# A change to a kernel

A Trainium2 kernel in Tile. Each change is traced through the code before it is run; then its result is given, and at the end why.

## The inputs

From the reference program:

~~~python
D_MODEL = 1024
BATCH = 1
SEQ = 1024
DEPTH = 1
MEM_LEN = 256
EPS = 1e-6
GLA_HEADS = 4
GLA_DK = 64
GLA_DV = 128
GLA_RANK = 16
GLA_TAU = 16.0
GLA_CHUNK = 64
SWA_HEADS = 8
SWA_KV_HEADS = 2
SWA_DH = 64
WINDOW = 128
REL_BUCKETS = 32
REL_MAX_DIST = 128
CROSS_HEADS = 4
CROSS_DH = D_MODEL // CROSS_HEADS
D_FF = 2816
CONV_WIDTH = 3
GLA_KW = GLA_HEADS * GLA_DK
GLA_VW = GLA_HEADS * GLA_DV
SWA_QW = SWA_HEADS * SWA_DH
SWA_KVW = SWA_KV_HEADS * SWA_DH
D_MIX = GLA_VW + SWA_QW
IN_SPLITS = (GLA_KW, GLA_KW, GLA_VW, GLA_VW, GLA_RANK, SWA_QW, SWA_KVW, SWA_KVW)
D_IN = 2320
kernel_name = "hybrid_gla_swa_parallel_heads"
_drawn_inputs = setup_inputs
def setup_inputs(seed: int = 0) -> dict:
    key = jax.random.key(seed)
    ks = jax.random.split(key, 24)
    f32 = jnp.float32
    def nrm(k, shape, scale):
        return jax.random.normal(k, shape, f32) * scale
    def gain(k, shape):
        return 1.0 + 0.02 * jax.random.normal(k, shape, f32)
    return {
        "x": nrm(ks[0], (BATCH, SEQ, D_MODEL), 1.0),
        "mem": nrm(ks[1], (BATCH, MEM_LEN, D_MODEL), 1.0),
        "norm_mix": gain(ks[2], (DEPTH, D_MODEL)),
        "w_in": nrm(ks[3], (DEPTH, D_MODEL, D_IN), D_MODEL ** -0.5),
        "w_alpha": nrm(ks[4], (DEPTH, GLA_RANK, GLA_KW), GLA_RANK ** -0.5),
        "b_alpha": nrm(ks[5], (DEPTH, GLA_KW), 0.1),
        "gla_gain": gain(ks[6], (DEPTH, GLA_DV)),
        "rel_bias": nrm(ks[7], (REL_BUCKETS, SWA_HEADS), 0.5),
        "sinks": nrm(ks[8], (DEPTH, SWA_HEADS), 0.5),
        "w_out": nrm(ks[9], (DEPTH, D_MIX, D_MODEL), D_MIX ** -0.5),
        "norm_cross": gain(ks[10], (DEPTH, D_MODEL)),
        "norm_mem": gain(ks[11], (DEPTH, D_MODEL)),
        "w_q_c": nrm(ks[12], (DEPTH, D_MODEL, D_MODEL), D_MODEL ** -0.5),
        "w_k_c": nrm(ks[13], (DEPTH, D_MODEL, D_MODEL), D_MODEL ** -0.5),
        "w_v_c": nrm(ks[14], (DEPTH, D_MODEL, D_MODEL), D_MODEL ** -0.5),
        "w_o_c": nrm(ks[15], (DEPTH, D_MODEL, D_MODEL), D_MODEL ** -0.5),
        "norm_ffn": gain(ks[16], (DEPTH, D_MODEL)),
        "w_up": nrm(ks[17], (DEPTH, D_MODEL, 2 * D_FF), D_MODEL ** -0.5),
        "conv_w": nrm(ks[18], (DEPTH, CONV_WIDTH, 2 * D_FF), CONV_WIDTH ** -0.5),
        "conv_b": nrm(ks[19], (DEPTH, 2 * D_FF), 0.01),
        "w_down": nrm(ks[20], (DEPTH, D_FF, D_MODEL), D_FF ** -0.5),
        "norm_final": gain(ks[21], (D_MODEL,)),
    }
def setup_inputs(seed=0):
    import zlib
    import numpy as np
    out = dict(_drawn_inputs(seed))
    spreads = {}
    factors = {'norm_mix': 3.032,
     'b_alpha': 2.792,
     'gla_gain': 6.208,
     'sinks': 28.939,
     'norm_cross': 8.0,
     'norm_mem': 8.0,
     'norm_ffn': 12.017,
     'conv_b': 24.029,
     'norm_final': 7.523}
    for name, (base, spread) in spreads.items():
        noise = np.random.default_rng([zlib.crc32(name.encode()), seed]).standard_normal(out[name].shape)
        drawn = base * np.exp(spread * noise) if base else spread * noise
        out[name] = __import__('jax').numpy.asarray(drawn.astype(out[name].dtype))
    for name, factor in factors.items():
        out[name] = (out[name] * factor).astype(out[name].dtype)
    return out
~~~

## The kernel

This version passes the check below. Parts that the changes do not touch are left out, as marked.

~~~python
import itertools
import math
from contextlib import ExitStack, contextmanager
import numpy as np
import concourse.bass as bass
import concourse.tile as tile
from concourse import mybir
from concourse.masks import make_identity
F32 = mybir.dt.float32
F32R = mybir.dt.float32r
BF16 = mybir.dt.bfloat16
I32 = mybir.dt.int32
# ... lines 13 to 15 left out
DRAM = bass.MemoryType.DRAM
P = 128
T = 1024
D = 1024
NT = T // P
NK = D // P
MEM = 256
# ... lines 23 to 26 left out
NREL = 383
# ... lines 28 to 44 left out
class Layer:
    def __init__(self, ctx, tc, a, out):
        self.tc, self.nc, self.a, self.out = tc, tc.nc, a, out
        e = ctx.enter_context
        self.const = e(tc.tile_pool(name="const", bufs=1))
        self.tiny = e(tc.tile_pool(name="tiny", bufs=3))
        self.dram = e(tc.tile_pool(name="dram", bufs=1, space=DRAM))
# ... lines 52 to 56 left out
    def pool(self, name, side="left"):
        with self.tc.tile_pool(name=name, bufs=1, side=side, reuse_waits="tile") as p:
            yield lambda tag, shape=(P, T), dt=F32, bufs=1: p.tile(list(shape), dt, name=self.name(tag), tag=tag,
                                                                  bufs=bufs)
    def wslot(self, s, shape=(P, NK, P)):
        return self.wnew("w", shape, F32R, NW)
    def stage(self, shape=(P, NK, P)):
        return self.wnew("st", shape, F32, 3)
    def small(self, s, shape, dt=F32, bufs=3):
        return self.tiny.tile(list(shape), dt, name=self.name(s), tag=s, bufs=bufs)
# ... lines 67 to 69 left out
    def banks(self, **roles):
        with self.tc.tile_pool(name=self.name("psum"), bufs=1, space=PSUM, reuse_waits="tile") as self.psum:
            self.roles = roles
            yield
    def bank(self, role):
        return self.psum.tile([P, 512], F32, name=self.name("ps" + role), tag=role, bufs=self.roles[role])
    def split(self, src, hi, lo, gain=None):
        nc = self.nc
        if gain is None:
            h = nc.scalar.copy(out=hi, in_=src)
            l = nc.vector.tensor_tensor(out=lo, in0=src, in1=hi.bitcast(F32), op=ALU.subtract)
        else:
            h = nc.scalar.mul(out=hi, in_=src, mul=gain)
            l = nc.vector.scalar_tensor_tensor(out=lo, in0=src, scalar=gain, in1=hi.bitcast(F32),
                                               op0=ALU.mult, op1=ALU.subtract)
        return h, l
    def load(self, pieces, shape=(P, NK, P), alloc=None, parts=1, gains=None):
        st = self.fetch(pieces, shape)
# ... lines 88 to 91 left out
        hi, lo = alloc("wh", shape), alloc("wl", shape)
# ... lines 93 to 96 left out
    def fetch(self, pieces, shape=(P, NK, P)):
        st = self.stage(shape)
        for dst, src in pieces:
# ... lines 100 to 104 left out
    def load_cols(self, w, c0, gains=None):
        return self.load(self.columns(w, c0), gains=gains)
    def mm3(self, out, lh, ll, rh, rl, start, stop):
        mm = self.nc.tensor.matmul
        mm(out, lhsT=lh, rhs=rh, start=start, stop=False)
        mm(out, lhsT=lh, rhs=rl, start=False, stop=False)
        mm(out, lhsT=ll, rhs=rh, start=False, stop=stop)
    def proj_t(self, w, act, evac, order=range(NK), role="F"):
        hi, lo = w
        order = list(order)
        for h in range(2):
            ps = self.bank(role)
            for k in order:
                xh, xl = act(k, h)
                self.mm3(ps, hi[:, k], lo[:, k], xh, xl, k == order[0], k == order[-1])
            evac(slice(512 * h, 512 * h + 512), ps)
# ... lines 121 to 145 left out
    def broadcast_rows(self, cols, bc, halves=(0, 1), role="O"):
# ... lines 147 to 154 left out
        ps = self.bank("O")
# ... lines 156 to 158 left out
        sl = slice(4 * half, 4 * half + 4)
        self.rsqrt(r[:, sl], ps[:, sl], D, 4)
    def rstd_of_sum(self, sq):
        nc = self.nc
        ps = self.bank("O")
        for i in range(NT):
            nc.tensor.matmul(ps[:, i:i + 1], lhsT=sq[:, i * P:(i + 1) * P], rhs=self.ones[:, 0:1],
                             start=True, stop=True)
        r = self.small("rstd", [P, NT])
        self.rsqrt(r, ps[:, :NT], D, NT)
        return r
# ... lines 170 to 175 left out
        self.ident = const.tile([P, P], F32, name="ident")
# ... lines 177 to 189 left out
        at = 0
        for nm, src, n in group:
# ... lines 192 to 194 left out
        ps = self.bank("O")
# ... lines 196 to 210 left out
    def v(self, nm, i=0):
        c = self.col[nm] + i
        return self.vec[:, c:c + 1]
# ... lines 214 to 220 left out
        ps = self.bank("O")
# ... lines 222 to 224 left out
        line = self.dram.tile([8, NREL], F32, name="line")
# ... lines 226 to 231 left out
        src = skew[:, 127:127 + P * (NREL - 1)].rearrange("h (q i) -> q h i", i=NREL - 1)
        self.bias = [new("bias", [P, 4, 256], bufs=2) for _ in range(2)]
# ... lines 234 to 237 left out
        ps = self.bank("O")
# ... lines 239 to 263 left out
        parts = [[new("wg", [P, 3, MEM], F32R, 8) for _ in range(2)] for _ in range(3)]
# ... lines 265 to 278 left out
        k_d = self.k_d = self.dram.tile([4, P, T], F32, name="k_d")
        v_d = self.v_d = self.dram.tile([4, P, T], F32, name="v_d")
        wv = a["w_v_c"][0].rearrange("(kt p) c -> p kt c", p=P)
        weights, banks, keys = {}, [], []
# ... lines 283 to 340 left out
        for k, (hi, lo) in enumerate(self.x):
# ... lines 342 to 361 left out
    def row_tile(self, i, weights, evac, role="F"):
        n, hs, ls = weights
        ps = self.bank(role)
        tk = slice(i * P, (i + 1) * P)
# ... lines 366 to 373 left out
        def evac(i, ps):
            r = self.rstd[:, i:i + 1]
            nc.scalar.mul(out=self.ga[:, i], in_=ps[:, 0:16], mul=r)
            for d, c in ((self.sv, 16), (self.gva, 144)):
                nc.vector.tensor_scalar(out=d[:, i], in0=ps[:, c:c + P], scalar1=r, scalar2=None, op0=ALU.mult)
# ... lines 379 to 394 left out
        st = [load_weights(0, 3), load_weights(3, 6)]
# ... lines 396 to 404 left out
        def transposed(i, k):
            tk = slice(i * P, (i + 1) * P)
            ps = self.bank("S").rearrange("p (k t) -> p k t", k=4)
            for q in range(4):
                nc.tensor.transpose(ps[:, q], xr[i][:, (k + q) * P:(k + q + 1) * P], self.ident)
            self.split(ps, xh[:, k:k + 4, tk], xl[:, k:k + 4, tk])
# ... lines 411 to 419 left out
        with self.tc.manual_schedule(engines={e.PE, e.DVE, e.Activation}):
# ... lines 421 to 448 left out
        def evac(i, ps):
            self.nc.vector.tensor_scalar(out=self.gvb[i // 2][:, i % 2], in0=ps[:, :n],
                                         scalar1=self.rstd[:, i:i + 1], scalar2=None, op0=ALU.mult)
        ps = [self.bank(r) for r in "FFS"]
# ... lines 453 to 470 left out
        for _ in self.cols_parts(t, w, scale):
# ... lines 472 to 474 left out
        hi, lo = w
# ... lines 476 to 487 left out
        first = [self.load_cols(w, 256, self.mix_gains(0, NK))]
# ... lines 489 to 505 left out
        self.sq = []
# ... lines 507 to 519 left out
        nc.scalar.copy(out=wal, in_=wf)
# ... lines 521 to 527 left out
        at = new("prob", [96, T], F32R, 4)
        halves = [slice(0, 512), slice(512, 1024)]
# ... lines 530 to 573 left out
        nc.scalar.copy(out=self.ke[:, g].rearrange("p i c -> p (i c)"), in_=pk)
# ... lines 575 to 623 left out
        with self.tc.manual_schedule(engines={mybir.EngineType.DVE, mybir.EngineType.Activation}):
# ... lines 625 to 697 left out
        ps = [self.bank("S").rearrange("p (q t v) -> p q t v", q=2, t=2) for _ in range(2)]
# ... lines 699 to 706 left out
    def gla_states(self, i, state, ps, new, between=None):
# ... lines 708 to 735 left out
    def gla_products(self, i, states):
        mm = self.nc.tensor.matmul
        po = [self.bank("F").rearrange("p (n v) -> p n v", n=4) for _ in range(2)]
        for q in range(2):
            for t in range(2):
                for p in range(2):
                    first = q == t == 0
                    mm(po[p][:, 2 * q + t], lhsT=self.att2[:, p, 2 * q + t], rhs=self.gla_v(i + q, 2 * t + p),
                       start=first, stop=False, skip_group_check=not first)
        for q in range(2):
            for t in range(2):
                for c, p in ((0, 0), (1, 1), (0, 1), (1, 0)):
                    pr = slice(64 * p, 64 * p + 64)
# ... lines 749 to 752 left out
    def gla_norm(self, po, new, after=None):
        nc = self.nc
        ssq = self.small("gssq", [P, 8])
        for p in range(2):
            sq = new("lse", [P, 512], bufs=2).rearrange("p (n v) -> p n v", n=4)
# ... lines 758 to 771 left out
    def gla_gated(self, i, o, new):
        nc = self.nc
        tk = slice(i * P, (i + 2) * P)
        gated = []
        for u in range(2):
            pt = self.bank("S").rearrange("p (t q) -> p t q", t=2)
# ... lines 778 to 786 left out
    def gla_split(self, i, gated):
        sl = slice((i % 4) * P, (i % 4 + 2) * P)
        for u in range(2):
            hi, lo = self.og[u][i // 4]
            self.split(gated[u], hi[:, :, sl], lo[:, :, sl])
    def swa(self, new, fill):
        nc = self.nc
        self.ow_d = self.dram.tile([2, 2, 2, P, T], F32, name="ow_d")
        with self.tc.manual_schedule(engines={mybir.EngineType.PE}):
            probs, last = self.swa_softmax(0, new)
            for b in range(NT):
                done = probs
                if b < NT - 1:
                    probs, last = self.swa_softmax(b + 1, new)
# ... lines 801 to 809 left out
    def swa_softmax(self, b, new):
# ... lines 811 to 814 left out
        ps = [[self.bank("S").rearrange("p (t k) -> p t k", t=2) for _ in range(2)] for _ in range(2)]
        for u in range(2):
            for t in range(2):
                for g in range(2):
                    pr = slice(64 * g, 64 * g + 64)
                    nc.tensor.matmul(ps[u][g][:, t, :nk], lhsT=self.sq[2 * u + t][pr, q], rhs=self.sk[pr, k0:k0 + nk],
                                     start=True, stop=True)
        probs = []
        for u in range(2):
            prob = new("prob", [P, 4, 256], bufs=4)
            mx = self.small("mx", [P, 4])
# ... lines 826 to 837 left out
            den = self.small("den", [P, 4])
            for n in range(4):
                last = nc.scalar.activation(out=prob[:, n, :nk], in_=prob[:, n, :nk], func=AF.Exp,
                                            bias=nm[:, n:n + 1], accum_out=den[:, n:n + 1])
# ... lines 842 to 850 left out
        return probs, last
    def swa_transposed(self, b, probs, new):
        nc = self.nc
        out = []
        for j in range(self.swa_keys(b)[1] // P):
            for g in range(2):
                pp = self.bank("S").rearrange("p (n q) -> p n q", n=4)
                for u in range(2):
                    for t in range(2):
                        nc.tensor.transpose(pp[:, 2 * u + t], probs[u][:, 2 * g + t, j * P:(j + 1) * P], self.ident)
                pts = new("pts", [P, 512], bufs=9)
                nc.scalar.copy(out=pts, in_=pp.rearrange("p n q -> p (n q)"))
                out.append(pts)
        return out
    def swa_values(self, b, pts, new):
# ... lines 866 to 868 left out
        po = self.bank("O")
        for j in range(nb):
            for g in range(2):
                nc.tensor.matmul(po[64 * g:64 * g + 64], lhsT=self.sv[:, k0 // P + j, 64 * g:64 * g + 64],
                                 rhs=pts[2 * j + g], start=j == 0, stop=j == nb - 1)
        ow = [new("pts", [P, 512], F32R, 9) for _ in range(2)]
        self.split(po, *ow)
        for s, t in enumerate(ow):
            for u in range(2):
                dst = self.ow_d[s, u, b // 4].rearrange("p (t q) -> p t q", t=2)[:, :, (b % 4) * P:(b % 4 + 1) * P]
                src = t[:, 256 * u:256 * u + 256].bitcast(F32).rearrange("p (t q) -> p t q", t=2)
                nc.gpsimd.dma_start(out=dst, in_=src)
    def swa_mix(self):
        for h in range(2):
            for u in range(2):
                hi, lo = (self.xnew("x", [P, 2, 512], F32R, 16) for _ in range(2))
                for t in range(2):
                    self.mix[4 + 2 * u + t, h] = (hi[:, t], lo[:, t])
# ... lines 887 to 940 stand in the diff
                return tuple(hcnew("act0", [P, 2, 512], F32R, 8) for _ in range(2))
            if n == "s3" or (n, q) in (("a22", 0), ("s2", 0)):
# ... lines 943 to 958 stand in the diff
                split("a21", q, x0, t1)
                yield
            for q in (0, 2):
                split("a11", q, x0, t0)
                yield
            split("a12", 0, x1, t0)
            yield
            split("a22", 0, x1, t1)
            yield
            for q in (0, 2):
                sums(q, a21, a11, a21, sub)
                split("s3", q, x0, t1)
                yield
            sums(0, a21, a22, a21, sub)
            sums(0, a22, a21, a11, add)
            yield
            split("s2", 0, x0, t1)
            yield
            sums(0, a12, a12, a21, sub)
            split("s4", 0, x1, t0)
            yield
        def middle():
            split("a12", 2, x1, t0)
            yield
        def late():
            split("a22", 2, x1, t1)
            yield
            sums(2, a21, a22, a21, sub)
            sums(2, a22, a21, a11, add)
            yield
            split("s2", 2, x0, t1)
            sums(2, a12, a12, a21, sub)
            yield
            split("s1", 0, x1, t1)
            split("s1", 2, x1, t1)
            yield
# ... lines 995 to 1073 stand in the diff
        for step in range(2):
            with self.tc.issue_after(marks[0].ins), self.tc.issue_after(marks[1].ins):
                w = next(weights)
            for _ in range(2 if step == 0 else 3):
                next(late, None)
        return w
    def out_weights(self, j, new):
        def room(tag, shape, dt, bufs):
            return new("pt", [P, 2, 512], F32R, 4).rearrange("p a c -> p (a c)").rearrange("p (k c) -> p k c", c=P)
        def halves():
            t = room(None, None, None, None)
            return iter((t[:, 0:4], t[:, 4:8]))
        return self.block_weights(self.a["w_o_c"][0], 2 * j * P, (2 * j + 1) * P, room, halves, j == 1)
    def out_add(self, x, sl, ps, tmp):
        nc = self.nc
        nc.vector.tensor_tensor(out=x, in0=ps, in1=x, op=ALU.add)
        if sl.start not in self.started:
            self.started.append(sl.start)
            nc.scalar.activation(out=self.ss[:, sl], in_=x, func=AF.Square)
        else:
            sq = tmp("sq", [P, 512], bufs=1)
            nc.scalar.activation(out=sq, in_=x, func=AF.Square)
            nc.vector.tensor_tensor(out=self.ss[:, sl], in0=self.ss[:, sl], in1=sq, op=ALU.add)
    def out_tiles(self, o8):
        for _ in range(2):
            self.h2.append(o8("o8", bufs=8))
            self.nc.sync.dma_start(out=self.h2[-1], in_=self.h1_d[len(self.h2) - 1])
# ... lines 1101 to 1107 stand in the diff
                banks[c, h] = self.bank("F")
            (wh, wl), act = w[c], self.wo[f"a{h + 1}{kh + 1}"]
            for q in range(4):
                self.mm3(banks[c, h], wh[:, 4 * kh + q], wl[:, 4 * kh + q], *act[q], kh == q == 0, kh == 1 and q == 3)
# ... lines 1112 to 1118 stand in the diff
        product(1, 1, 1)
        yield
    def out_pair(self, j, weights, h, tmp, role, order, between):
        nc = self.nc
        tt, mm = nc.vector.tensor_tensor, nc.tensor.matmul
        b11, b21, b22, w1, w2, w3, w4 = weights
        left = dict(zip("1234567", (b11, b21, b22, w4, w1, w2, w3)))
        right = dict(zip("1234567", (self.wo[n] for n in ("a11", "a12", "s4", "a22", "s1", "s2", "s3"))))
        banks = [self.bank(role) for _ in range(3)]
        at = dict(zip(order, (0, 1, 0, 2, 0, 2, 0) if j == 1 else (0, 1, 2, 0, 1, 2, 0)))
        t0, t1 = slice(0, 512), slice(512, 1024)
        v1, u2, s5 = (tmp("c", [P, 512], bufs=3) for _ in range(3))
        def product(n):
            ps = banks[at[n]]
            new = n in "1456"
            for q in range(4):
                for i, (l, r) in enumerate(((0, 0), (0, 1), (1, 0))):
                    mm(ps, lhsT=left[n][l][:, q], rhs=right[n][q][r], start=new and q == 0 and i == 0,
                       stop=new and q == 3 and i == 2, skip_group_check=not new)
            return ps
        def out(i, sl, ps, u=None):
            if u is not None:
                tt(out=u, in0=ps, in1=u, op=ALU.add)
                ps = u
            self.out_add(h[i][:, sl], sl, ps, tmp)
        for n in order:
            ps = product(n)
            if n == "1":
                nc.scalar.copy(out=v1, in_=ps)
            elif n == "2":
                out(0, t0, ps)
            elif n == "3":
                out(1, t0, ps, u2)
            elif n == "5":
                nc.scalar.copy(out=s5, in_=ps)
            elif n == "6":
# ... lines 1155 to 1165 left out
        ps = self.bank("T")
# ... lines 1167 to 1170 left out
        nc.scalar.copy(out=t, in_=ps)
        nc.gpsimd.dma_start(out=self.h2_d[4 * half:4 * half + 4, :, tile * P:(tile + 1) * P].rearrange("i p c -> p i c"),
                            in_=t)
    def cross_out(self, new, tmp, o8, weights, bc):
# ... lines 1175 to 1184 left out
        def turn(j, which):
            hi, lo = (new("q", [P, 2, 512], F32R, 8) for _ in range(2)) if which[0] == 0 else u.pop()
# ... lines 1187 to 1212 left out
        for j in range(1, last + 1):
# ... lines 1214 to 1218 left out
            if j == last - 1:
                weights = [weights, self.plain_weights(0)]
                weights, plain = weights
        turn(last, (1,))
        banks = [self.bank("F") for _ in range(2)]
# ... lines 1224 to 1228 left out
        for k in range(NK):
            hi, lo = u[k // 2]
# ... lines 1231 to 1234 left out
    def ffn_norm(self, anew, hcnew, bc):
        self.ab = {}
        for h, kh in ((1, 0), (1, 1), (0, 0), (0, 1)):
            sl = slice(512 * h, 512 * h + 512)
            if (h, kh) == (1, 0):
                parts = [self.act_part(hcnew, 1) for _ in range(2)]
# ... lines 1241 to 1250 left out
    def ffn_sums(self):
        tt = self.nc.vector.tensor_tensor
        t0, t1 = slice(0, 512), slice(512, 1024)
        self.s = [[] for _ in range(4)]
        for q in range(4):
            x0, x1 = self.h2[q], self.h2[4 + q]
# ... lines 1257 to 1262 left out
    def ffn_split_sums(self, hcnew, which):
        for n, half in which:
            parts = [self.act_part(hcnew, half) for _ in range(2)]
# ... lines 1266 to 1271 left out
    def up_plain(self, w, new, us=None):
        done = us is not None
        us = us or [new("uy", bufs=4) for _ in range(2)]
        for h in range(done, 2):
            banks = [self.bank(role) for role in "FS"]
# ... lines 1277 to 1283 left out
        def halves():
            return iter([wnew("w2", [P, 4, P], F32R, 4) for _ in range(2)])
        _, _, weights = self.block_weights(self.a["w_up"][0], j * P, DFF + j * P, wnew, halves)
        return weights
    def block_weights(self, w, cg, cv, wnew, halves, t14_first=False):
        nc = self.nc
        tt = nc.vector.tensor_tensor
        src = w.rearrange("(kt p) c -> p kt c", p=P)
        g, v = self.stage(), self.stage()
        nc.sync.dma_start(out=g, in_=src[:, :, cg:cg + P])
        nc.sync.dma_start(out=v, in_=src[:, :, cv:cv + P])
        def parts(t, slot):
            hi, lo = slot(), slot()
            self.split(t, hi, lo)
            return [(hi[:, c:c + 4], lo[:, c:c + 4]) for c in range(0, t.shape[1], 4)]
        lo4, hi4 = slice(0, 4), slice(4, 8)
        b11, b21 = parts(g, lambda: self.wslot("w"))
        yield
        b22 = halves()
        b22, = parts(v[:, hi4], lambda: next(b22))
        tt(out=g[:, lo4], in0=v[:, lo4], in1=g[:, lo4], op=ALU.subtract)
        tt(out=v[:, lo4], in0=v[:, hi4], in1=v[:, lo4], op=ALU.subtract)
        tt(out=v[:, hi4], in0=v[:, hi4], in1=g[:, lo4], op=ALU.subtract)
        tt(out=g[:, hi4], in0=g[:, hi4], in1=v[:, hi4], op=ALU.subtract)
        if t14_first:
            t1, t4 = parts(g, lambda: self.wslot("w"))
            yield
        t3, t2 = parts(v, lambda: wnew("wx", [P, NK, P], F32R, 2))
        if not t14_first:
            yield
            t1, t4 = parts(g, lambda: self.wslot("w"))
        yield b11, b21, b22, t1, t2, t3, t4
    def up_winograd(self, j, weights, new, xnew):
        nc = self.nc
        tt = nc.vector.tensor_tensor
        b11, b21, b22, t1, t2, t3, t4 = weights
        s1, s2, s3, s4 = self.s
        def product(ps, b, a, first):
            for q in range(4):
                for n, (l, r) in enumerate(((0, 0), (0, 1), (1, 0))):
                    nc.tensor.matmul(ps, lhsT=b[l][:, q], rhs=a[q][r], start=first and q == 0 and n == 0,
                                     stop=first and q == 3 and n == 2, skip_group_check=not first)
        ug, uv = new("uy", bufs=4), new("uy", bufs=4)
        v1, u2, u3 = (xnew("c", [P, 512], bufs=4) for _ in range(3))
        p1, p6, p5 = (self.bank("FS"[j % 2]) for _ in range(3))
        t0, t1s = slice(0, 512), slice(512, 1024)
        product(p1, b11, self.ab[0, 0], True)
        nc.scalar.copy(out=v1, in_=p1)
        product(p6, t2, s2, True)
        tt(out=u2, in0=p6, in1=v1, op=ALU.add)
        product(p1, b21, self.ab[0, 1], False)
        nc.scalar.copy(out=ug[:, t0], in_=p1)
        product(p6, t3, s3, False)
        tt(out=u3, in0=p6, in1=v1, op=ALU.add)
        product(p5, t1, s1, True)
        tt(out=uv[:, t1s], in0=p5, in1=u3, op=ALU.add)
        product(p1, t4, self.ab[1, 1], True)
        tt(out=ug[:, t1s], in0=p1, in1=u3, op=ALU.add)
        product(p5, b22, s4, False)
        tt(out=uv[:, t0], in0=p5, in1=u2, op=ALU.add)
# ... lines 1344 to 1362 left out
        slots = iter([lambda: pre("pre", [P, 2, 512], F32, 6)] * 6 + [lambda: hcnew("act0", [P, 2, 512], F32, 8)] * 8 +
                     [lambda: hcnew("act1", [P, 2, 512], F32, 8)] * 8 +
                     [lambda: self.dnew("res", [P, 2, 512], F32, 17)] * 17)
# ... lines 1366 to 1389 left out
    def ffn_down(self, pre, hcnew):
        nc, n = self.nc, NJ // 2
        tt = nc.vector.tensor_tensor
        sub, add, mult = ALU.subtract, ALU.add, ALU.mult
        a, b, blocks, ends, stream = self.down_loads(pre, hcnew)
        a11, a12, a21, a22 = a[0, 0], a[0, 1], a[1, 0], a[1, 1]
        b11, b12, b21, b22 = b[0, 0], b[0, 1], b[1, 0], b[1, 1]
# ... lines 1397 to 1402 left out
        def operand(src, new=None):
# ... lines 1404 to 1409 left out
        def product(ps, left, right, first, before=(), later=(), ops=(), tail=1, end=None):
# ... lines 1411 to 1461 left out
        def row_factors(t, count, c, part=None):
# ... lines 1463 to 1526 left out
        def s1(k):
# ... lines 1528 to 1532 left out
        late = [half_row(c12[i], c11[i], i, 0) for i in range(4)]
# ... lines 1534 to 1543 left out
        before = [snapshot(x[i], c22[i], 4 + i, 1) for i in range(4)]
# ... lines 1545 to 1551 left out
        def s4(k):
# ... lines 1553 to 1555 left out
        r, steps = row_factors(4, 4, 0)
# ... lines 1557 to 1593 left out
        product(y, s4, lambda k: b22[k], False, [half_row(x[i], c21[i], 4 + i, 0) for i in range(4)], later, tail=4,
                end=end)
    def run(self):
        self.mix = {}
        wstack, psums = ExitStack(), ExitStack()
        self.wnew = wstack.enter_context(self.pool("wpool", "right"))
        xs = ExitStack()
        with xs:
            self.xnew = xs.enter_context(self.pool("xpool", "right"))
            with self.pool("keep") as keep:
                psums.enter_context(self.banks(F=2, S=4, O=2))
                self.constants()
                with self.pool("p1") as new:
# ... lines 1607 to 1610 left out
                    self.vectors(self.vec_rows[7:], new, self.nc.gpsimd)
                    self.swa_bias(new)
                    self.gla_gates(keep, new)
                    self.cols_swa(new)
                    self.save_x(new)
                    self.gate_silu(self.swa(new, self.swa_fill(keep)))
                    first = self.row_weights([(640, 384)], range(4))
                with self.pool("p2") as new, self.tc.manual_schedule(engines={mybir.EngineType.PE}):
                    n, hs, ls = self.row_weights([(640, 384)], range(4, NK), lambda s, sh: new("wg", sh, F32R, 8))
                    rows = self.memory_rows()
                    self.rows_b(new, (n, first[1] + hs, first[2] + ls), self.memory_transposed(rows, new))
                    prepare, multiply = self.memory_parts(new)
                    xs.close()
                    self.xnew = xs.enter_context(self.pool("mix", "right"))
                    self.gla(new, prepare, multiply)
            hcs, o8s = ExitStack(), ExitStack()
            hcs.enter_context(self.pool("shift"))("shift", [P, 304])
# ... lines 1628 to 1641 stand in the diff
                    plain, banks = self.cross_out(new, sqnew, o8, weights, bc)
            pres = ExitStack()
            with self.pool("a", "right") as anew, self.pool("u", "right") as new, ExitStack() as wxs:
                with o8s:
                    with sqs:
                        us = [new("uy", bufs=4) for _ in range(2)]
                        for u, ps in zip(us, banks):
                            self.nc.vector.tensor_tensor(out=u[:, :512], in0=ps, in1=bc[:, :512], op=ALU.mult)
                        self.ffn_norm(anew, hcnew, bc)
                    wnew = wxs.enter_context(self.pool("wx", "right"))
                    us = self.up_plain(plain, new, us)
                    for j in range(1, NPLAIN):
                        weights = self.plain_weights(j)
                        if j == 1:
                            self.ffn_sums()
                        silu = self.ffn_up(j - 1, us, new)
                        us = self.up_plain(weights, new)
                    self.ffn_split_sums(hcnew, ((2, 0), (1, 0)))
                    weights = self.up_weights(NPLAIN, wnew)
                    self.ffn_split_sums(hcnew, ((3, 1), (4, 1)))
                    silu = self.ffn_up(NPLAIN - 1, us, new)
                pre = pres.enter_context(self.pool("pre"))
                with self.pool("xy") as xnew:
                    for j in range(NPLAIN, NJ):
# ... lines 1666 to 1668 left out
                        if j == NJ - 1:
                            down = self.ffn_down(pre, hcnew)
                            next(down)
                        silu = self.ffn_up(j, us, new)
            self.act_set(EXP_LN, silu)
            with wstack, hcs, pres, self.pool("res") as self.dnew:
                list(down)
_INS = ["x", "mem", "norm_mix", "w_in", "w_alpha", "b_alpha", "gla_gain", "rel_bias", "sinks", "w_out",
        "norm_cross", "norm_mem", "w_q_c", "w_k_c", "w_v_c", "w_o_c", "norm_ffn", "w_up", "conv_w", "conv_b",
# ... lines 1678 to 1693 left out
~~~

## The check

Each version is built for the chip and then run in the instruction-level simulator with its race detector on. The run must end, and the outputs must be finite and agree with the reference within bounds. A version can fail by a data race, a semaphore race, a deadlock, NaN or inf, wrong values, a read of memory that it has not written, or a refusal by the build. The simulator fills memory that was never written with NaN and refuses most reads of bytes that still belong to an earlier tile. Tile gives a tile its slot at its first write; tiles of one tag take their slots in the order in which the code first writes them, while other ready work may be reordered; a deadlock over slots is found when the kernel is built. The race detector takes semaphore waits and drains, with what follows from them, as order. Queue order serves between TensorE's matmuls and transposes, except in the row-tile case below; on another engine it does not order a compute instruction's write after an earlier compute instruction's read, whatever the distance. It also counts as data races, when nothing orders them, two engines on one PSUM bank and 32-partition quadrant, reads included; two matmuls from different row tiles of one tiling mode into one bank and quadrant; and two Pool instructions in which different Q7 cores both read or both write the same 16 partitions, the cores being counted from each operand's start partition. A wait on an engine's compute instruction covers its earlier compute instructions. Most reads of SBUF or PSUM bytes last written under another tensor's name are refused, padding included.

## Change 1, to the kernel above

~~~diff
--- before.py
+++ after.py
@@ -887,54 +887,62 @@
                 for s, t in enumerate((hi, lo)):
                     self.nc.sync.dma_start(out=t.bitcast(F32).rearrange("p t q -> p (t q)"), in_=self.ow_d[s, u, h])
                     yield
-    def mix_out(self, new, hcnew):
+    def mix_out(self, new, hcnew, o8):
         nc, a = self.nc, self.a
+        tt = nc.vector.tensor_tensor
+        sub, add = ALU.subtract, ALU.add
+        t0, t1 = slice(0, 512), slice(512, 1024)
         w = a["w_out"][0]
         self.h1_d = self.dram.tile([NK, P, T], F32, name="h1_d")
-        self.hc = []
+        self.xg = [o8("o8", bufs=8) for _ in range(NK)]
+        self.qa = {}
+        parts = {}
         ss = self.bc_tile("ss")
+        def block(n, q, src):
+            if q % 2 == 0:
+                parts[n] = self.act_part(hcnew, 0 if n in ("a11", "a12") else 1)
+            hi, lo = (t[:, q % 2] for t in parts[n])
+            self.split(src, hi, lo)
+            self.qa.setdefault(n, []).append((hi, lo))
         for j in range(NK):
             c = slice(j * P, (j + 1) * P)
             pieces = [(lambda t: t[:, 0:4], w[0:512, c].rearrange("(kt p) c -> p kt c", p=P))]
             for g in range(2):
                 pieces.append((lambda t, g=g: t[64 * g:64 * g + 64, 4:8],
                                w[512 + 256 * g:768 + 256 * g, c].rearrange("(kt p) c -> p kt c", p=64)))
-            if j % 2 == 0:
-                self.hc.append(self.act_pair(hcnew))
             def evac(sl, ps, j=j):
                 res = new("res", [P, 512], bufs=3)
                 nc.gpsimd.dma_start(out=res, in_=self.xt_d[j, :, sl])
-                hi, lo = self.hc[j // 2][sl.start // 512]
-                self.add_residual(ps, res, ss[:, sl], j == 0, hi[:, j % 2], lo[:, j % 2], self.v("norm_cross", j), new)
+                tt(out=res, in0=ps, in1=res, op=add)
+                x, x0, q, late = self.xg[j], self.xg[j % 4], j % 4, j >= 4
+                nc.scalar.mul(out=x[:, sl], in_=res, mul=self.v("norm_cross", j))
+                if sl.start == 0:
+                    block("a12" if late else "a11", q, x[:, t0])
+                elif late:
+                    block("a22", q, x[:, t1])
+                    tt(out=x0[:, t1], in0=x[:, t1], in1=x0[:, t1], op=sub)
+                    tt(out=x[:, t1], in0=x0[:, t1], in1=x0[:, t0], op=add)
+                    tt(out=x[:, t0], in0=x[:, t0], in1=x0[:, t1], op=sub)
+                else:
+                    tt(out=x[:, t1], in0=x[:, t0], in1=x[:, t1], op=sub)
+                    block("s3", q, x[:, t1])
+                if j == 0:
+                    nc.scalar.activation(out=ss[:, sl], in_=res, func=AF.Square)
+                else:
+                    sq = new("sq", [P, 512], bufs=2)
+                    nc.scalar.activation(out=sq, in_=res, func=AF.Square)
+                    tt(out=ss[:, sl], in0=ss[:, sl], in1=sq, op=add)
                 nc.gpsimd.dma_start(out=self.h1_d[j, :, sl], in_=res)
             with self.tc.issue_after(self.turned.ins), self.tc.issue_after(self.scaled.ins):
                 self.proj_t(self.load(pieces), lambda k, h: self.mix[k, h], evac, order=(4, 5, 6, 7, 0, 1, 2, 3),
                             role="FS"[j % 2])
         self.ss_cross = ss
     @staticmethod
-    def act_pair(new):
-        return [Layer.act_part(new, h) for h in range(2)]
-    @staticmethod
     def act_part(new, h):
         return tuple(new(f"act{h}", [P, 2, 512], F32R, 8) for _ in range(2))
-    @staticmethod
-    def paired(acts):
-        return lambda k, h: tuple(t[:, k % 2] for t in acts[k // 2][h])
-    def add_residual(self, ps, res, ss, first, hi, lo, gain, new):
-        nc = self.nc
-        nc.vector.tensor_tensor(out=res, in0=ps, in1=res, op=ALU.add)
-        if hi is not None:
-            self.split(res, hi, lo, gain)
-        if first:
-            nc.scalar.activation(out=ss, in_=res, func=AF.Square)
-        else:
-            sq = new("sq", [P, 512], bufs=2)
-            nc.scalar.activation(out=sq, in_=res, func=AF.Square)
-            nc.vector.tensor_tensor(out=ss, in0=ss, in1=sq, op=ALU.add)
     def out_operands(self, new, hcnew):
         tt = self.nc.vector.tensor_tensor
         t0, t1 = slice(0, 512), slice(512, 1024)
-        x0, x1 = self.oc[:4], self.oc[4:]
         self.wo = {n: [None] * 4 for n in ("a11", "a12", "a21", "a22", "s1", "s2", "s3", "s4")}
         def pair(n, q):
             if n in ("a11", "a12"):
@@ -943,16 +951,17 @@
                 return tuple(hcnew("act1", [P, 2, 512], F32R, 8) for _ in range(2))
             tag, bufs = ("kv", 4) if n == "s4" else ("q", 8)
             return tuple(new(tag, [P, 2, 512], F32R, bufs) for _ in range(2))
-        def split(n, q, tiles, sl):
+        def split(n, q, at, sl):
             hi, lo = pair(n, q)
             for i in range(2):
-                self.split(tiles[q + i][:, sl], hi[:, i], lo[:, i])
+                self.split(self.oc[at + q + i][:, sl], hi[:, i], lo[:, i])
                 self.wo[n][q + i] = (hi[:, i], lo[:, i])
         def sums(q, out, x, y, op):
             for i in (q, q + 1):
                 tt(out=out(i), in0=x(i), in1=y(i), op=op)
-        a11, a21 = (lambda i: x0[i][:, t0]), (lambda i: x0[i][:, t1])
-        a12, a22 = (lambda i: x1[i][:, t0]), (lambda i: x1[i][:, t1])
+        x0, x1 = 0, 4
+        a11, a21 = (lambda i: self.oc[i][:, t0]), (lambda i: self.oc[i][:, t1])
+        a12, a22 = (lambda i: self.oc[4 + i][:, t0]), (lambda i: self.oc[4 + i][:, t1])
         sub, add = ALU.subtract, ALU.add
         def early():
             for q in (0, 2):
@@ -995,79 +1004,197 @@
             split("s4", 2, x1, t0)
             yield
         return early, middle, late
-    def cross(self, new, cpnew, o8, hcnew):
+    def query_sums(self, new):
+        for n, at, sl in (("s2", 0, slice(512, 1024)), ("s1", 4, slice(512, 1024)), ("s4", 4, slice(0, 512))):
+            self.qa[n] = []
+            for q in range(0, 4, 2):
+                hi, lo = (new("sx", [P, 2, 512], F32R, 12) for _ in range(2))
+                for i in range(2):
+                    self.split(self.xg[at + q + i][:, sl], hi[:, i], lo[:, i])
+                    self.qa[n].append((hi[:, i], lo[:, i]))
+    def query_weights(self, h, new):
+        def halves():
+            return iter([new("w2", [P, 4, P], F32R, 4) for _ in range(2)])
+        _, _, weights = self.block_weights(self.a["w_q_c"][0], 2 * h * P, (2 * h + 1) * P, new, halves)
+        return weights
+    def query_pair(self, weights, order, banks, tmp, o8):
+        nc, mm = self.nc, self.nc.tensor.matmul
+        tt, add = nc.vector.tensor_tensor, ALU.add
+        b11, b21, b22, w1, w2, w3, w4 = weights
+        left = dict(zip("1234567", (b11, b21, b22, w4, w1, w2, w3)))
+        right = dict(zip("1234567", (self.qa[n] for n in ("a11", "a12", "s4", "a22", "s1", "s2", "s3"))))
+        out = [[o8("o8", dt=F32R, bufs=8) for _ in range(2)] for _ in range(2)]
+        t0, t1 = slice(0, 512), slice(512, 1024)
+        v1, u2, u3 = (tmp("c", [P, 512], bufs=3) for _ in range(3))
+        ps, first = {}, order == "1276543"
+        def put(d, sl, src):
+            self.split(src, out[d][0][:, sl], out[d][1][:, sl])
+        def summed(d, sl, x, y, to):
+            tt(out=to, in0=x, in1=y, op=add)
+            put(d, sl, to)
+        for n in order:
+            new = n in "1456" or (first and n == "7")
+            if new:
+                ps[n] = self.bank(banks[n])
+            else:
+                ps[n] = ps[{"2": "1", "7": "6", "3": "5"}[n]]
+            for q in range(4):
+                for i, (l, r) in enumerate(((0, 0), (0, 1), (1, 0))):
+                    mm(ps[n], lhsT=left[n][l][:, q], rhs=right[n][q][r], start=new and q == 0 and i == 0,
+                       stop=new and q == 3 and i == 2, skip_group_check=not new)
+            if n == "1":
+                nc.scalar.copy(out=v1, in_=ps[n])
+            elif n == "2":
+                put(0, t0, ps[n])
+            elif n == "6":
+                tt(out=u2, in0=ps[n], in1=v1, op=add)
+                if first:
+                    tt(out=u3, in0=ps["7"], in1=u2, op=add)
+            elif n == "7" and not first:
+                tt(out=u3, in0=ps[n], in1=v1, op=add)
+            elif n == "5":
+                summed(1, t1, ps[n], u3, v1)
+            elif n == "4":
+                summed(0, t1, ps[n], u3, u3)
+            elif n == "3":
+                summed(1, t0, ps[n], u2, u2)
+        return out
+    def cross_scales(self):
+        nc = self.nc
+        self.rs = self.small("rs16", [P, NT], bufs=1)
+        self.nrs = self.small("nrs16", [P, NT], bufs=1)
+        rc = self.rstd_of_sum(self.ss_cross)
+        nc.vector.tensor_scalar(out=self.rs, in0=rc, scalar1=1.0 / 16, scalar2=None, op0=ALU.mult)
+        nc.vector.tensor_scalar(out=self.nrs, in0=rc, scalar1=-1.0 / 16, scalar2=None, op0=ALU.mult)
+    def memory_load(self, src, t):
+        self.nc.sync.dma_start(out=t.bitcast(F32).rearrange("p s d m -> p (s d m)"), in_=src)
+        return t
+    def scores(self, q, kt, g):
+        ps = self.bank("S").rearrange("p (i k) -> p i k", i=2)
+        for i in range(2):
+            tk = slice((2 * g + i) * P, (2 * g + i + 1) * P)
+            for d in range(2):
+                self.mm3(ps[:, i], q[d][0][:, tk], q[d][1][:, tk], kt[:, 0, d], kt[:, 1, d], d == 0, d == 1)
+        return ps
+    def softmax(self, ps, g, cpnew):
+        nc = self.nc
+        mx = self.small("cmx", [P, 2])
+        nc.vector.tensor_reduce(out=mx, in_=ps, axis=mybir.AxisListType.X, op=ALU.max)
+        nc.vector.tensor_tensor(out=mx, in0=mx, in1=self.nrs[:, 2 * g:2 * g + 2], op=ALU.mult)
+        pr = cpnew("cp", [P, 2, MEM], bufs=3)
+        den = self.small("cden", [P, 2])
+        for i in range(2):
+            nc.scalar.activation(out=pr[:, i], in_=ps[:, i], func=AF.Exp, bias=mx[:, i:i + 1],
+                                 scale=self.rs[:, 2 * g + i:2 * g + i + 1], accum_out=den[:, i:i + 1])
+        nc.vector.reciprocal(out=den, in_=den)
+        for i in range(2):
+            nc.vector.tensor_scalar(out=pr[:, i], in0=pr[:, i], scalar1=den[:, i:i + 1], scalar2=None, op0=ALU.mult)
+        return pr
+    def queries(self, new, tmp, cpnew, kt, o8):
+        nc = self.nc
+        q_d = self.dram.tile([2, 2, 2, P, T], F32, name="q_d")
+        weights = self.query_weights(2, new)
+        self.query_sums(new)
+        q = {}
+        for n, h in enumerate((2, 3, 0, 1)):
+            order = "1276543" if n == 0 else "1627543"
+            banks = dict(zip("14567", "FFSFF" if n == 0 else "SSSS" if n == 1 else "FFFF"))
+            ready = weights
+            q[h] = self.query_pair(ready, order, banks, tmp, o8)
+            if n < 3:
+                weights = self.query_weights((2, 3, 0, 1)[n + 1], new)
+            if n == 0:
+                self.cross_scales()
+            if h > 1:
+                for d in range(2):
+                    for s in range(2):
+                        nc.gpsimd.dma_start(out=q_d[h - 2, d, s], in_=q[h][d][s].bitcast(F32))
+            if h == 0:
+                ps = [self.scores(q[0], kt, g) for g in range(4)]
+        return q, q_d, ps
+    def cross(self, new, cpnew, o8, hcnew, q, q_d, kt, ps):
         nc, a = self.nc, self.a
-        rs = self.small("rs16", [P, NT], bufs=1)
-        nrs = self.small("nrs16", [P, NT], bufs=1)
         self.oc = []
-        act = self.paired(self.hc)
-        for h in range(4):
-            q = [(new("q", dt=F32R, bufs=8), new("q", dt=F32R, bufs=8)) for _ in range(2)]
-            kt = new("kv", [P, 2, 2, MEM], F32R, 4)
-            vm = new("kv", [P, 2, 2, MEM], F32R, 4)
-            nc.sync.dma_start(out=kt.bitcast(F32).rearrange("p s d m -> p (s d m)"), in_=self.k_d[h])
-            nc.sync.dma_start(out=vm.bitcast(F32).rearrange("p s d m -> p (s d m)"), in_=self.v_d[h])
+        kts, vms, probs, parts = {0: kt}, {}, {}, {}
+        def keys(h):
+            kts[h] = self.memory_load(self.k_d[h], new("kv", [P, 2, 2, MEM], F32R, 4))
+        def memory_values(h):
+            vms[h] = self.memory_load(self.v_d[h], new("kv", [P, 2, 2, MEM], F32R, 4))
+        def reload(h):
+            q[h] = [[new("q", dt=F32R, bufs=8) for _ in range(2)] for _ in range(2)]
             for d in range(2):
-                def evac(sl, ps, d=d):
-                    self.split(ps, q[d][0][:, sl], q[d][1][:, sl])
-                self.proj_t(self.load_cols(a["w_q_c"][0], (2 * h + d) * P), act, evac)
-                if h == d == 0:
-                    rc = self.rstd_of_sum(self.ss_cross)
-                    nc.vector.tensor_scalar(out=rs, in0=rc, scalar1=1.0 / 16, scalar2=None, op0=ALU.mult)
-                    nc.vector.tensor_scalar(out=nrs, in0=rc, scalar1=-1.0 / 16, scalar2=None, op0=ALU.mult)
-            oc = [o8("o8", bufs=8) for _ in range(2)]
-            side = iter(())
-            if h == 3:
-                self.oc += oc
+                for s in range(2):
+                    nc.sync.dma_start(out=q[h][d][s].bitcast(F32), in_=q_d[h - 2, d, s])
+        def transposed(h, g):
+            if g % 2 == 0:
+                parts[h, g // 2] = [new("pt", [P, 2, 512], F32R, 4) for _ in range(2)]
+            pt = self.bank("T").rearrange("p (k q) -> p k q", k=2)
+            pr = probs.pop((h, g))
+            for k in range(2):
+                for i in range(2):
+                    nc.tensor.transpose(pt[:, k, i * P:(i + 1) * P], pr[:, i, k * P:(k + 1) * P], self.ident)
+            sl = slice(256 * (g % 2), 256 * (g % 2) + 256)
+            return self.split(pt, *(t[:, :, sl] for t in parts[h, g // 2]))
+        def values(h, n, role):
+            if n == 0:
+                self.oc += [o8("o8", bufs=8) for _ in range(2)]
+            pth, ptl = parts.pop((h, n))
+            for d in range(2):
+                ps = self.bank(role)
+                c = slice(P * d, P * d + P)
+                for k in range(2):
+                    self.mm3(ps, vms[h][:, 0, k, c], vms[h][:, 1, k, c], pth[:, k], ptl[:, k], k == 0, k == 1)
+                nc.scalar.copy(out=self.oc[2 * h + d][:, 512 * n:512 * n + 512], in_=ps)
+        def steps(side, count):
+            for _ in range(count):
+                next(side, None)
+        keys(1)
+        memory_values(0)
+        reload(2)
+        memory_values(1)
+        keys(2)
+        reload(3)
+        for h in range(3):
+            if h == 2:
                 early, middle, late = self.out_operands(new, hcnew)
-                side = early()
-            for n in range(2):
-                pth, ptl = new("pt", [P, 2, 512], F32R, 4), new("pt", [P, 2, 512], F32R, 4)
-                if h == 3 and n == 0:
-                    plain = [self.load_cols(a["w_o_c"][0], c * P) for c in range(2)]
-                elif h == 3:
-                    weights = self.out_weights(1, new)
-                    next(weights)
-                    side = itertools.chain(middle(), side)
-                for g in range(2 * n, 2 * n + 2):
-                    ps = self.bank("S").rearrange("p (i k) -> p i k", i=2)
-                    for i in range(2):
-                        tk = slice((2 * g + i) * P, (2 * g + i + 1) * P)
-                        for d in range(2):
-                            self.mm3(ps[:, i], q[d][0][:, tk], q[d][1][:, tk], kt[:, 0, d], kt[:, 1, d],
-                                     d == 0, d == 1)
-                    mx = self.small("cmx", [P, 2])
-                    nc.vector.tensor_reduce(out=mx, in_=ps, axis=mybir.AxisListType.X, op=ALU.max)
-                    nc.vector.tensor_tensor(out=mx, in0=mx, in1=nrs[:, 2 * g:2 * g + 2], op=ALU.mult)
-                    pr = cpnew("cp", [P, 2, MEM], bufs=3)
-                    den = self.small("cden", [P, 2])
-                    for i in range(2):
-                        nc.scalar.activation(out=pr[:, i], in_=ps[:, i], func=AF.Exp, bias=mx[:, i:i + 1],
-                                             scale=rs[:, 2 * g + i:2 * g + i + 1], accum_out=den[:, i:i + 1])
-                    nc.vector.reciprocal(out=den, in_=den)
-                    for i in range(2):
-                        nc.vector.tensor_scalar(out=pr[:, i], in0=pr[:, i], scalar1=den[:, i:i + 1], scalar2=None,
-                                                op0=ALU.mult)
-                    pt = self.bank("T").rearrange("p (k q) -> p k q", k=2)
-                    for k in range(2):
-                        for i in range(2):
-                            nc.tensor.transpose(pt[:, k, i * P:(i + 1) * P], pr[:, i, k * P:(k + 1) * P], self.ident)
-                    sl = slice(256 * (g % 2), 256 * (g % 2) + 256)
-                    marks = self.split(pt, pth[:, :, sl], ptl[:, :, sl])
-                    for _ in range(4):
-                        next(side, None)
-                for d in range(2):
-                    ps = self.bank("O")
-                    c = slice(P * d, P * d + P)
-                    for k in range(2):
-                        self.mm3(ps, vm[:, 0, k, c], vm[:, 1, k, c], pth[:, k], ptl[:, k], k == 0, k == 1)
-                    nc.scalar.copy(out=oc[d][:, 512 * n:512 * n + 512], in_=ps)
-            if h < 3:
-                self.oc += oc
-        for _ in side:
+                early = early()
+                plain = [self.load_cols(a["w_o_c"][0], c * P) for c in range(2)]
+            for g in range(4):
+                if h == 0:
+                    probs[0, g] = self.softmax(ps[g], g, cpnew)
+                transposed(h, g)
+                score = self.scores(q[h + 1], kts[h + 1], g)
+                if g == 0 and h:
+                    values(h - 1, 1, "F")
+                    memory_values(h + 1)
+                    if h == 1:
+                        keys(3)
+                if g == 2:
+                    values(h, 0, "F")
+                probs[h + 1, g] = self.softmax(score, g, cpnew)
+                if h == 2 and g:
+                    steps(early, 1)
+        first = self.out_first(plain, o8, lambda tag, shape, bufs: cpnew("cp", shape, bufs=3))
+        transposed(3, 0)
+        values(2, 1, "F")
+        steps(early, 2)
+        next(first)
+        transposed(3, 1)
+        steps(early, 2)
+        next(first)
+        values(3, 0, "S")
+        transposed(3, 2)
+        weights = self.out_weights(1, new)
+        next(weights)
+        steps(early, 4)
+        next(first)
+        marks = transposed(3, 3)
+        for _ in early:
             pass
+        for _ in middle():
+            pass
+        values(3, 1, "S")
         late = late()
-        first = self.out_first(plain, o8, lambda tag, shape, bufs: cpnew("cp", shape, bufs=3))
         next(first)
         next(late)
         next(first)
@@ -1101,7 +1228,6 @@
     def out_first(self, w, o8, tmp):
         self.h2, self.started = [], []
         self.ss = self.bc_tile("ss")
-        self.out_tiles(o8)
         banks = {}
         def product(c, h, kh):
             if kh == 0:
@@ -1112,7 +1238,11 @@
             if kh == 1:
                 sl = slice(512 * h, 512 * h + 512)
                 self.out_add(self.h2[c][:, sl], sl, banks[c, h], tmp)
-        for key in ((0, 0, 0), (1, 0, 0), (0, 1, 0), (0, 0, 1), (1, 1, 0), (1, 0, 1)):
+        for key in ((0, 0, 0), (1, 0, 0), (0, 1, 0)):
+            product(*key)
+            yield
+        self.out_tiles(o8)
+        for key in ((0, 0, 1), (1, 1, 0), (1, 0, 1)):
             product(*key)
         yield
         product(0, 1, 1)
@@ -1628,14 +1758,21 @@
             hcnew = hcs.enter_context(self.pool("hc"))
             o8 = o8s.enter_context(self.pool("o8"))
             with self.pool("p3") as new:
-                self.mix_out(new, hcnew)
+                self.mix_out(new, hcnew, o8)
         self.g_d = self.dram.tile([NJ, P, T], F32, name="g_d")
         psums.close()
         with self.banks(F=3, S=3, T=1, O=1):
             sqs = ExitStack()
+            heads = ExitStack()
+            with self.tc.manual_schedule(engines={mybir.EngineType.PE}):
+                kvnew = heads.enter_context(self.pool("kv0"))
+                cpnew = heads.enter_context(self.pool("cp"))
+                kt = self.memory_load(self.k_d[0], kvnew("kt", [P, 2, 2, MEM], F32R))
+                with self.pool("cq") as tmp, self.pool("pq", "right") as new:
+                    queries = self.queries(new, tmp, cpnew, kt, o8)
             with self.pool("p4", "right") as new:
-                with self.pool("cp") as cpnew:
-                    weights = self.cross(new, cpnew, o8, hcnew)
+                with heads, self.tc.manual_schedule(engines={mybir.EngineType.PE}):
+                    weights = self.cross(new, cpnew, o8, hcnew, *queries[:2], kt, queries[2])
                 sqnew = sqs.enter_context(self.pool("sq"))
                 bc = sqnew("bc")
                 with self.tc.manual_schedule(engines={mybir.EngineType.PE}):
~~~

### Trace

1. The diff, in order.
 - `mix_out`: takes `o8`, puts gained rows in `self.xg` (8 tiles of tag `o8`), splits them into `act0`/`act1` tiles, and forms sums in place.
 - `act_pair`, `paired` and `add_residual` go. `out_operands` indexes `self.oc` only when its steps run.
 - New `query_sums` (`sx`, 12), `query_weights` (`w2`, `wx`), `query_pair` (`c`, banks F/S, out to `o8`), `cross_scales`, `scores` (bank S), `softmax` (`cmx`, `cden`, `cp`), `queries` (DRAM `q_d`).
 - `cross`: pipelined by head, with q reloaded for heads 2 and 3. Tags `kv`, `q`, `pt`; banks T, S, F.
 - `out_first`: yields between products, with `out_tiles` later.
 - `run`: pools `kv0`, `cp`, `cq`, `pq`; PE in manual order.

2. Activation sums. For j<4, `x[:, t1]` becomes a11-a21, which is s3. For j>=4, `x0[:, t1]` becomes a22-(a11-a21)=s2, `x[:, t1]` becomes s2+a11=a21+a22=s1, and `x[:, t0]` becomes a12-s2=s4. `query_sums` reads s2 at 0/t1, s1 at 4/t1 and s4 at 4/t0. These match. Tag `act0` gets a11 and a12, 4 tiles each; `act1` gets s3 and a22, 4 each. That is 8 in each, equal to the bufs.

3. Weight blocks. The code gives t1=b12-b11, t3=b22-b12, t2=t3+b11, t4=b21-t2. Products: P1+P2 goes to (d0,t0); P5+u3 to (d1,t1); P4+u3 to (d0,t1); P5+P3+u2 to (d1,t0). With order "1276543", 7 opens its own bank and `u3` = P7+u2. With "1627543", 7 accumulates on 6 and `u3` adds v1. Both are the correct Winograd form. Each accumulating product starts from a bank begun by `start=new`, and nothing else starts a group in that bank in between.

4. Banks in `query_pair`. For n=0, F is taken by 1, 7, 6, 4 and S by 5. The fourth F tile waits for product 1's bank, whose reader `put(0, t0, ps[n])` is earlier in the code. For n=1, S is taken by 1, 6, 5, 4; the fourth again waits for a bank already read. This closes without trouble.

5. `o8` slots: xg takes 0-7 and its last reads are in `query_sums`. q[2] takes 0-3, q[3] 4-7, q[0] 0-3 after the stores of q[2] to `q_d`, and q[1] 4-7. oc[0..1] follow the last read of q[0]. All those readers stand before the next writer.

6. Space. During the queries: hc 64 KiB, o8 32, kv0 4, cp 6, cq 6, pq 48+8+8=64, st 12, giving 188 plus w. The unchanged last up stage holds hc 64, a 48 (three of the four `ab` blocks), u 16, wx 16, pre 24, xy 8, st 12: also 188 plus w, with const and shift live in both. The new peak does not exceed what already fits.

7. `kv` in `cross` (4 slots): k1, v0, v1, k2; then v2 over k1, k3 over v0, v3 over k2. Each predecessor's last read is traced earlier: k1 in the scores of h=0, v0 in `values(0, 1)`, k2 in the scores of h=1. `q`: q[2] and q[3] fill 8; a21 then reuses q[2]'s four, whose scores ended in h=1. No trouble here.

8. `out_first`: three steps in h=2 give a21 (q 0, 2) and a11 (q 0); two more give a11 (q 2) and a12 (q 0), so `product(0,0,0)` has all of a11. `middle()` and the end of `early` precede the fourth `next(first)`, so a12 is complete, and oc[0..1] have had their last reads before `out_tiles`.

9. S banks at the turn from `queries` to `cross`. Does a bank exist for each score tile? `banks(F=3, S=3, T=1, O=1)` gives three. `ps = [self.scores(q[0], kt, g) for g in range(4)]` writes four S tiles: ps0, ps1, ps2 take the three slots. ps3 waits until ps0 is released. ps0's readers are in `softmax(ps[0], 0, cpnew)`, the first softmax in `cross`. It runs on DVE and ACT, needs only `nrs`, `rs` and a first `cmx`, `cp` and `cden`, and its `cp` pool is already open. So ps0 frees and ps3 is written. This point alone is not a cycle.

10. The next S tile. In h=0, g=0 the code order is `softmax(ps[0])`, `transposed(0, 0)`, `score = self.scores(q[1], kts[1], 0)`, then `probs[1, 0] = softmax(score)`. At this score the slots hold ps1, ps2, ps3. It needs one of them released. ps1 is read only by `softmax(ps[1], 1, cpnew)`, traced in g=1; ps2 and ps3 are read later still.

11. Can `softmax(ps[1])` run ahead of `softmax(score)`? Its first instruction writes a `cmx` tile. First writes of tag `cmx` follow the code: (0,0), (1,0), (0,1). Tile (1,0) is written by the reduction that reads `score`, so (0,1) cannot be written before it. Tags `cp` and `cden` have the same order. A free third buffer does not change the order.

12. Cycle: the score(1,0) matmul waits for ps1's bank; ps1 waits for its max in `cmx`(0,1) and its exps into `cp`(0,1); those follow the first writes of `cmx`(1,0) and `cp`(1,0); those wait for score(1,0). Freeing ps2 or ps3 comes later in the same order. PE in manual order offers no other route, and only tag S serves scores. The count is not marginal: three pending head-0 tiles fill all three banks when a fourth is demanded.

13. In later heads only one score is outstanding before its softmax, so the trouble is at h=0 alone.

14. Weighing: algebra, operands, `o8`/`kv`/`q` slots and space all close. The slot cycle in S is independent of timing, given the order of first writes, and is met when the schedule is built, before any simulation. The forecast is a deadlock found by the build.

Verdict before the run: it deadlocks (chance of passing: 22 in 100).

### Result

The version deadlocked.

~~~text
DeadlockException: Deadlock detected!
Tile st1039_5970 (needed by I-5972, InstDMACopy from kernel.py::1424) is waiting for a slot of tag 'st' of pool 'wpool' (bufs=3); all of that tag's slots are held by st1038_5969, st980_5605, st981_5606.
Tile psS847_4978 (needed by I-4979, InstMatmult from kernel.py::109) is waiting for a slot of tag 'S' of pool 'psum719' (bufs=3); all of that tag's slots are held by psS815_4779, psS816_4792, psS817_4805.
Tile kv887_5179 (needed by I-5180, InstDMACopy from kernel.py::1070) is waiting for a slot of tag 'kv' of pool 'p4' (bufs=4); all of that tag's slots are held by kv829_4935, kv830_4937, kv835_4947, kv836_4949.
If the tiles on a line above must be live at the same time, raise bufs= for their tag or give some of them another tag.
  line 1828, in kernel: nc = build({n: v.shape for n, v in arrays.items()})
  line 1821, in build: with tile.TileContext(nc) as tc, ExitStack() as ctx:
~~~

## Trying a fix

Steps 10 to 12 found this fault. psS847 is the first score tile of head 1; psS815, psS816 and psS817, holding all three buffers of S, are ps[1] to ps[3]. The st and kv waits stand behind it. A repair must trace each head-0 softmax one group earlier.

~~~diff
--- before.py
+++ after.py
@@ -1155,4 +1155,5 @@
         keys(2)
         reload(3)
+        probs[0, 0] = self.softmax(ps[0], 0, cpnew)
         for h in range(3):
             if h == 2:
@@ -1161,7 +1162,7 @@
                 plain = [self.load_cols(a["w_o_c"][0], c * P) for c in range(2)]
             for g in range(4):
-                if h == 0:
-                    probs[0, g] = self.softmax(ps[g], g, cpnew)
                 transposed(h, g)
+                if h == 0 and g < 3:
+                    probs[0, g + 1] = self.softmax(ps[g + 1], g + 1, cpnew)
                 score = self.scores(q[h + 1], kts[h + 1], g)
                 if g == 0 and h:
~~~

Before score (1,0), ps[1] now has its softmax, so a bank returns; groups 1 and 2 likewise free ps[2] and ps[3]. Tag `cp` has three buffers: (1,2) waits for the transposes of (0,3), and (1,3) for those of (1,0). Both stand later in the code, but neither needs the waiting softmax, and TensorE reaches both. The remaining risk is a fault in the tail of `cross`, which the first one hid. Chance of passing: 70 in 100.

The patched version passed the check.

The pass confirms that with each later head-0 softmax traced ahead of the competing score the build finds an order, and that the `cp` waits named in the forecast resolve; the patched version was not run on a chip. The patch cures the fault, and all four early head-0 scores stay. The "must" before the patch is too strict: this order is one repair and not the only one. By the same count of banks, computing fewer head-0 scores ahead would also leave a bank for score (1,0). S could not simply grow: 3 + 3 + 1 + 1 already takes all eight PSUM banks.

## Why change 1 failed

Tiles of one tag are first written in code order; that is the stated rule for Tile. It keeps `softmax(ps[1], 1, cpnew)` behind `softmax(score)`, although its input is ready, and the count of three comes from `banks(F=3, S=3, T=1, O=1)`. Before the change each `ps` was read by its softmax in the same turn of g, so no score tile stayed unread across another score.

On a chip. The build stops while the instructions are being ordered, so no program exists and nothing reaches a chip.

The trace in hindsight. The forecast was right, and by the real cause. Steps 9 to 12 decided it, and step 13 rightly confined the trouble to h=0: the patched version changes only the head-0 softmaxes and passes.

Both space sums of step 6 give 188 KiB, though its 48 KiB for pool `a` rests partly on left-out lines of `ffn_norm`.

The failing build stopped before any simulation and settled nothing on values or races. The pass of the patched version does: the check found no race and no wrong value in it.

To carry over. When a change computes several tiles of one tag ahead of the code that reads them, count the ones still unread at the next request for that tag. Then check whether their readers' first writes of other shared tags come after an instruction that needs the missing slot.
